# A change to a kernel

A Trainium2 kernel in raw Bass. Each change is traced through the code before it is run; then its result is given, and at the end why.

## The inputs

From the reference program:

~~~python
D_MODEL = 1024
BATCH = 1
SEQ = 512
DEPTH = 1
DEC_BATCH = 8
DEC_SEQ = 16
PAST_LEN = 128
CHUNK = 64
N_HEADS = 8
HEAD_DIM = 64
V_DIM = 2 * HEAD_DIM
QK_WIDTH = N_HEADS * 2 * HEAD_DIM
ATTN_WIDTH = N_HEADS * V_DIM
ATTN_SCALE = HEAD_DIM ** -0.5
Q_BLOCK = 128
C_CONV = D_MODEL
CONV_K = 31
SPLITS = [QK_WIDTH, 2 * QK_WIDTH, 2 * QK_WIDTH + ATTN_WIDTH, 2 * QK_WIDTH + ATTN_WIDTH + 2 * C_CONV]
W_IN_COLS = SPLITS[-1] + 2 * D_MODEL
PEER_HEADS = 8
N_KEYS = 128
N_EXPERTS = N_KEYS * N_KEYS
PEER_TOPK = 16
D_KEY = 256
D_KEY_HALF = D_KEY // 2
PEER_BLOCK = 128
EPS = 1e-6
NEG_INF = -1e30
kernel_name = "chunk_causal_diffattn_conformer_peer"
_drawn_inputs = setup_inputs
def setup_inputs(seed: int = 0) -> dict:
    key = jax.random.key(seed)
    ks = jax.random.split(key, 32)
    f32 = jnp.float32
    def nrm(k, shape, scale):
        return jax.random.normal(k, shape, f32) * scale
    L = DEPTH
    return {
        "x_prompt": nrm(ks[0], (BATCH, SEQ, D_MODEL), 1.0),
        "x_sample": nrm(ks[1], (DEC_BATCH, DEC_SEQ, D_MODEL), 1.0),
        "cache_k": nrm(ks[2], (L, DEC_BATCH, PAST_LEN, N_HEADS, 2, HEAD_DIM), 1.0),
        "cache_v": nrm(ks[3], (L, DEC_BATCH, PAST_LEN, N_HEADS, V_DIM), 1.0),
        "cache_conv": nrm(ks[4], (L, DEC_BATCH, CONV_K - 1, C_CONV), 1.0),
        "g_mix": 1.0 + nrm(ks[5], (L, D_MODEL), 0.02),
        "w_in": nrm(ks[6], (L, D_MODEL, W_IN_COLS), D_MODEL ** -0.5),
        "b_gate": nrm(ks[7], (L, 2 * D_MODEL), 0.01),
        "g_qn": 1.0 + nrm(ks[8], (L, HEAD_DIM), 0.02),
        "g_kn": 1.0 + nrm(ks[9], (L, HEAD_DIM), 0.02),
        "lam_q1": nrm(ks[10], (L, HEAD_DIM), 0.1),
        "lam_k1": nrm(ks[11], (L, HEAD_DIM), 0.1),
        "lam_q2": nrm(ks[12], (L, HEAD_DIM), 0.1),
        "lam_k2": nrm(ks[13], (L, HEAD_DIM), 0.1),
        "g_sub": 1.0 + nrm(ks[14], (L, V_DIM), 0.02),
        "w_attn_out": nrm(ks[15], (L, ATTN_WIDTH, D_MODEL), ATTN_WIDTH ** -0.5),
        "w_dw": nrm(ks[16], (L, CONV_K, 1, C_CONV), CONV_K ** -0.5),
        "b_dw": nrm(ks[17], (L, C_CONV), 0.01),
        "g_cln": 1.0 + nrm(ks[18], (L, C_CONV), 0.02),
        "b_cln": nrm(ks[19], (L, C_CONV), 0.01),
        "w_conv_out": nrm(ks[20], (L, C_CONV, D_MODEL), C_CONV ** -0.5),
        "w_out": nrm(ks[21], (L, D_MODEL, D_MODEL), D_MODEL ** -0.5),
        "g_ffn": 1.0 + nrm(ks[22], (L, D_MODEL), 0.02),
        "w_pq": nrm(ks[23], (L, D_MODEL, PEER_HEADS * D_KEY), D_MODEL ** -0.5),
        "sub_keys": nrm(ks[24], (L, PEER_HEADS, 2, N_KEYS, D_KEY_HALF), D_KEY_HALF ** -0.5),
        "expert_u": nrm(ks[25], (L, N_EXPERTS, D_MODEL), D_MODEL ** -0.5),
        "expert_v": nrm(ks[26], (L, N_EXPERTS, D_MODEL), PEER_HEADS ** -0.5),
    }
def setup_inputs(seed=0):
    import zlib
    import numpy as np
    out = dict(_drawn_inputs(seed))
    spreads = {}
    factors = {'b_gate': 6.527,
     'g_qn': 3.113,
     'lam_q1': 132.067,
     'g_sub': 37.352,
     'b_dw': 3.855,
     'g_cln': 43.871,
     'b_cln': 83.431,
     'lam_q2': 28.728,
     'g_ffn': 16.35,
     'lam_k2': 8.0}
    for name, (base, spread) in spreads.items():
        noise = np.random.default_rng([zlib.crc32(name.encode()), seed]).standard_normal(out[name].shape)
        drawn = base * np.exp(spread * noise) if base else spread * noise
        out[name] = __import__('jax').numpy.asarray(drawn.astype(out[name].dtype))
    for name, factor in factors.items():
        out[name] = (out[name] * factor).astype(out[name].dtype)
    return out
~~~

## The kernel

This version passes the check below. Parts that the changes do not touch are left out, as marked.

~~~python
import math
from contextlib import ExitStack
import concourse.bass as bass
from concourse import mybir
ALU = mybir.AluOpType
ACT = mybir.ActivationFunctionType
AX_X = mybir.AxisListType.X
F32 = mybir.dt.float32
U32 = mybir.dt.uint32
P = 128
D = 1024
DT = D // P
PROMPT = 512
TOK = 640
TILES = TOK // P
CHUNK = 64
HEADS = 8
DH = 64
STREAMS = 8
NEW = 16
PAST = 128
TAPS = 31
HIST = TAPS - 1
EPS = 1e-6
NEG = -1e30
SCALE = DH ** -0.5
LAMBDA_INIT = 0.8 - 0.6 * math.exp(-0.3 * 0)
PH = 8
TOPK = 16
NKEYS = 128
T_OF = (256, 256, STREAMS * NEW)
NT = (2, 2, 1)
FIRST_ROW = (0, 256, PROMPT)
# ... lines 34 to 42 stand in the diff
AUX = 27
ROOTS = 18
RZ = 19
GATHERS = TILES * PH * TOPK
PER_TILE = PH * TOPK
IDX_RING = 4
ROUTES = TILES * PH
C_GMIX, C_BGATE, C_BDW, C_GCLN, C_BCLN, C_GSUB, C_GQ, C_M, C_NM, C_EPS = 0, 8, 24, 32, 40, 48, 49, 51, 52, 53
C_I32, C_DW = 54, 86
COLS = C_DW + DT * TAPS
R_LAM, R_IOTA, R_GFFN = 0, 4 * DH, 4 * DH + TOPK
ROWS = R_GFFN
U_T = HIST + 256
U_S = HIST + NEW
def block_number(g, b):
    return BLOCKS * g + b
def emptied_by_act(b):
    return QK <= b < MERGE or (MERGE <= b < OUT and b % 2 == 0) or b >= PQ
def emptied(n):
    kind = emptied_by_act(n % BLOCKS)
    return sum(emptied_by_act(b % BLOCKS) == kind for b in range(n + 1))
def position(n):
# ... lines 65 to 72 left out
    return 16 * (at // W_RING + 1)
class Chain:
    def __init__(self, eng, sem):
        self.eng, self.sem, self.n = eng, sem, 0
    def did(self, instruction):
        self.n += 1
        instruction.then_inc(self.sem, 1)
    def settled(self):
        self.eng.wait_ge(self.sem, self.n)
    def restart(self):
        self.settled()
        self.eng.sem_clear(self.sem)
        self.n = 0
def chunks(g):
    return TAPS - DVE_TAPS[g]
def diags_before(g):
    return sum(DT * chunks(k) for k in range(g))
def taps_before(g):
    return sum(DT * DVE_TAPS[k] for k in range(g))
class Weave:
    def __init__(self, gather, search):
        self.gather, self.search = gather, search
# ... lines 95 to 104 stand in the diff
                if self.i == PER_TILE * (self.held + 1):
                    self.held += 1
                    self.due = self.i - HOLD
                else:
                    self.gather(self.i)
                    self.i += 1
            else:
                return
    def pay(self, cost):
        self.due += cost * GATHERS_PER_US
        self.go_on()
        self.due = min(self.due, self.i + 4.0)
    def close(self):
# ... lines 118 to 131 stand in the diff
    def part(self, f):
        self.parts[f.__name__] = f
        return f
    def __call__(self, name, *at):
        if name in self.parts:
            self.parts[name](*at)
def walk(do, gather, search, mark=None):
    weave = Weave(gather, search)
    pay = weave.pay
    def block(name, g, i, cost):
        for part in range(2):
            do(name, g, i, part)
            pay(cost / 2)
    for g in range(GROUPS):
        do("norm", g)
        pay(8)
        for j in range(DT):
            if j >= 1:
                do("glu_out", g, j - 1)
            block("glu", g, j, COST_GLU[g])
        for s in range(12):
            if s >= 4:
                do("heads", g, s - 4)
            if 3 <= s < 11:
                do("roots", g, s - 3)
            if s == 0:
                do("glu_out", g, DT - 1)
            elif s < 9:
                do("qk_out", g, s - 1)
# ... lines 161 to 181 stand in the diff
        do("lnsum", g)
        pay(2)
        for h in range(HEADS + 1):
            do("onorm", g, h)
            pay(COST_ONORM[g])
        do("lnsq", g)
        pay(4)
        for j in range(DT + 1):
            if j < DT:
                do("gates_out", g, j)
            if j >= 1:
                do("merge_out", g, j - 1)
            if j < DT:
                block("project", g, j, COST_GLU[g])
            if j + 1 < DT:
                block("gates", g, j + 1, COST_GLU[g])
        for i in range(5):
            if i >= 1:
                do("out_out", g, i - 1)
            if i < 4:
                block("out", g, i, COST_GLU[g])
        do("rows", g)
        pay(6)
        def scored(h):
            do("scores_out", g, h)
            weave.scored = PH * FIRST_TILE[g] + (h + 1 if h < PH - 1 else PH * NT[g])
        first = 0
        if g == 0:
            block("query", g, 0, 7)
            do("query_out", g, 0)
            do("scores", g, 0)
            scored(0)
            first = 1
        for h in range(first, PH + 3):
            if h - 3 >= first:
                scored(h - 3)
            if first <= h - 1 < PH:
                do("query_out", g, h - 1)
            if h < PH:
                block("query", g, h, COST_GLU[g])
            if first <= h - 2 < PH:
                do("scores", g, h - 2)
            pay(1)
# ... lines 225 to 244 left out
    slots, before = [], []
# ... lines 246 to 258 left out
def encoder(nc, ctx, x, xT, wts, keys_d, cols_d, rows_d, consts_d, caches, hist, exp_uv,
            y_p, y_s, k_p, v_p, c_p, k_s, v_s, c_s):
    def sb(name, n):
        return ctx.enter_context(nc.sbuf_tensor(name, [P, n], F32))
    def sem(name):
        return ctx.enter_context(nc.semaphore(name))
# ... lines 265 to 272 left out
    work, srch = sb("work", 3072), sb("srch", 1200)
    sq_r, rz_r = sb("sq", 2 * 512), sb("rz", 2 * 512)
    psum = ctx.enter_context(nc.psum_tensor("psum", [P, 8, 512], F32))
# ... lines 276 to 299 left out
    sq = [sq_r[:, s * 512:(s + 1) * 512] for s in range(2)]
    rz = [rz_r[:, s * 512:(s + 1) * 512] for s in range(2)]
    res = [res_r[:, 16 * n:16 * n + 16].rearrange("p (j c) -> p j c", j=4) for n in range(IDX_RING)]
    idx = [idx_r[:, 16 * n:16 * n + 16].bitcast(U32) for n in range(IDX_RING)]
    wst = [wst_r[:, s * 128:(s + 1) * 128].rearrange("p (j t) -> p j t", j=4) for s in range(2)]
    probs = [work[:, s * 1024:(s + 1) * 1024].rearrange("p (m k) -> p m k", m=2) for s in range(2)]
    diffT = [work[:, 2048 + s * 512:2560 + s * 512] for s in range(2)]
    sp_probs = [work[:, 1024 + s * 256:1280 + s * 256] for s in range(4)]
    sT = [work[:, 512 + s * 128:640 + s * 128].rearrange("p (n h q) -> p n h q", n=2, h=4) for s in range(2)]
    qs = [work[:, s * 512:(s + 1) * 512] for s in range(2)]
    sc_out = [work[:, 1024 + s * 512:1536 + s * 512] for s in range(2)]
    sc = [srch[:, s * 256:(s + 1) * 256].rearrange("p (m k) -> p m k", m=2) for s in range(2)]
    cand, cand2 = srch[:, 512:768], srch[:, 768:1024]
    sr = [srch[:, 768 + k * P:768 + (k + 1) * P] for k in range(2)]
    eq = [srch[:, 512 + 256 * k:768 + 256 * k].rearrange("p (k a) -> p k a", k=TOPK) for k in range(2)]
    tv = srch[:, 1024:1056].rearrange("p (h a) -> p h a", h=2)
    bs, ex = srch[:, 1056:1072], srch[:, 1072:1088]
    ij = [srch[:, 1088 + 16 * k:1104 + 16 * k] for k in range(2)]
    words = srch[:, 1120:1168].bitcast(U32)
    ti = words[:, 0:32].rearrange("p (h a) -> p h a", h=2)
    bj = words[:, 32:48]
    ab = [rows_t[:, 0:16].bitcast(U32), rows_t[:, 16:32].bitcast(U32)]
# ... lines 322 to 328 stand in the diff
    mx, nmx, den, rden = [[small[:, 8 + 8 * k + 4 * s:10 + 8 * k + 4 * s] for s in range(2)] for k in range(4)]
    s_mx, s_nmx, s_den = [[one(40 + 4 * k + s) for s in range(2)] for k in range(3)]
    s_rden = [small[:, 56 + 4 * s:58 + 4 * s] for s in range(2)]
    a_dot = [small[:, 64 + 4 * s:68 + 4 * s] for s in range(2)]
    a_act = [small[:, 72 + 4 * s:76 + 4 * s] for s in range(2)]
    w4 = small[:, 80:84]
    minus_lam, row_sign, gsub = lam[:, 4:5], lam[:, 5:6], lam[:, 7:8]
    col = lambda c: cols[:, c:c + 1]
    w_dw = cols[:, C_DW:C_DW + DT * TAPS].rearrange("p (c k) -> p c k", c=DT)
    eps = col(C_EPS)
    acc = psum[:, 0:2, :]
# ... lines 340 to 349 stand in the diff
    sc_stored, sc_landed = [[sem(f"{n}{s}") for s in range(2)] for n in ("sc_stored", "sc_landed")]
    w_landed = [sem(f"w_landed{s}") for s in range(W_RING)]
    uv_landed = [sem(f"uv_landed{s}") for s in range(SLOTS)]
    k_stored, v_stored, c_stored, y_stored = [sem(n) for n in ("k_stored", "v_stored", "c_stored", "y_stored")]
    hx_stored = [sem(f"hx_stored{n}") for n in range(TILES)]
    bd_zero, hist_zero, bd_ready, lam_sum, lam_exp, lam_ready = [sem(n) for n in (
        "bd_zero", "hist_zero", "bd_ready", "lam_sum", "lam_exp", "lam_ready")]
    blk_ps, blk_act, blk_dve = sem("blk_ps"), sem("blk_act"), sem("blk_dve")
    sq_ready, sq_used, aux_ps, aux_read, root_ready, rz_used = [sem(n) for n in ("sq_ready", "sq_used", "aux_ps", "aux_read", "root_ready", "rz_used")]
    xn_ready, gate_ready, tap, tail_kept, diag_made, diag_used, conv_ps, conv_added = [sem(n) for n in (
        "xn_ready", "gate_ready", "tap", "tail_kept", "diag_made", "diag_used", "conv_ps", "conv_added")]
    s_ps, s_max, s_exp, s_prob, s_pT, s_pTs, s_out, s_done = [sem("s_" + n) for n in (
        "logits", "max_ready", "exp_ready", "probs", "probsT_ps", "probsT", "out_ps", "out_done")]
    p_ps, p_max, p_exp, p_prob, p_pT, p_pTs, p_out, p_done, p_masked = [sem("p_" + n) for n in (
        "logits", "max_ready", "exp_ready", "probs", "probsT_ps", "probsT", "out_ps", "out_done", "masked")]
    s_masked = sem("s_masked")
    o_ready, y_cent, y_norm, y_ready, m_ready = [sem(n) for n in ("o_ready", "y_cent", "y_norm", "y_ready", "m_ready")]
    r_sq, r_ln, r_std, x2_ready, x2T_ps, x2T_done = [sem(n) for n in ("r_sq", "r_ln", "r_std", "x2_ready", "x2T_ps", "x2T_done")]
    sc_ready, best_ready, exp_ready, ig_ready, sp_ps, sp_done, idx_ready = [sem(n) for n in (
        "sc_ready", "best_ready", "gate_exp", "ig_ready", "sp_ps", "sp_done", "idx_ready")]
    dots, acted, diag_ready, v_used, y_done = [sem(n) for n in ("dots", "acted", "diag_ready", "v_used", "y_done")]
    dve_did = sem("dve_did")
# ... lines 372 to 411 left out
    def _(pool):
        nc.gpsimd.memset(u[:, :, 0:HIST], 0.0).then_inc(hist_zero, 1)
        def free(m):
# ... lines 415 to 421 left out
            elif SLOT[m] >= FIRST_SLOTS + 4:
                pool.wait_ge(blk_ps, GROUPS * BLOCKS)
            elif SLOT[m] >= FIRST_SLOTS + 2:
                pool.wait_ge(conv_added, GROUPS * DT)
                pool.wait_ge(c_stored, 32)
            elif SLOT[m] >= FIRST_SLOTS:
                pool.wait_ge(p_out, 32)
                pool.wait_ge(v_stored, 32)
        for i in range(GATHERS):
            tile, q = divmod(i, PER_TILE)
            h, c = divmod(q, TOPK)
# ... lines 433 to 440 left out
            if c == 0:
                pool.wait_ge(idx_ready, k + 1)
# ... lines 443 to 451 left out
    def _(pe):
# ... lines 453 to 458 left out
        def by_channel(n, g, part, rows_of, first=False):
            T = T_OF[g]
# ... lines 461 to 481 left out
        def aux_free(a):
            if 1 <= a % AUX <= 9:
                pe.wait_ge(aux_read, a)
            elif a >= 2:
                pe.wait_ge(aux_read, a - 1)
        def square_sum(a, s, n, weights):
            pe.wait_ge(sq_ready, s + 1)
            aux_free(a)
            nc.tensor.matmul(aux(a)[:, 0:n], weights, sq[s % 2][:, 0:n], start=True, stop=True).then_inc(aux_ps, 1)
        @front.part
        def norm(g):
            T, a = T_OF[g], AUX * g
            aux_free(a)
            if g >= 1:
                pe.wait_ge(x2T_done, FIRST_TILE[g])
            for c in range(DT):
                pe.wait_ge(sq_ready, SQUARES * g + c + 1)
                last = nc.tensor.matmul(aux(a)[:, 0:T], ones, sq[c % 2][:, 0:T], start=(c == 0), stop=(c == DT - 1)).then_inc(sq_used, 1)
            nc.tensor.matmul(aux(a)[:, 511:512], ones, ones[:, 0:1], start=True, stop=True).then_inc(aux_ps, 1)
        @front.part
        def glu(g, j, part):
            by_channel(block_number(g, GLU + j), g, part, xn[g], first=(j == 0))
        @front.part
        def sums(g, i):
            s = SQUARES * g + 8 + i
            a = AUX * g + 1 + i
            pe.wait_ge(sq_ready, s + 1)
            aux_free(a)
            nc.tensor.matmul(aux(a)[:, 0:2 * T_OF[g]], halves, sq[s % 2][:, 0:2 * T_OF[g]], start=True, stop=True).then_inc(aux_ps, 1)
        @front.part
        def qk(g, i, part):
            by_channel(block_number(g, QK + i), g, part, xn[g])
# ... lines 514 to 519 stand in the diff
                at = FIRST_CACHE + s
                if half == 0:
                    pe.wait_ge(w_landed[at % W_RING], landed_count(at))
                if n == 0:
                    pe.wait_ge(bd_ready, 2)
                    pe.wait_ge(head_ready, 8 * (LIVE + 1))
                    pe.wait_ge(blk_act, emptied(block_number(LIVE, V + 3)))
                    pe.wait_ge(aux_read, AUX * LIVE + 9)
                if n >= 2:
                    pe.wait_ge(s_exp, n - 1)
                for k in range(4):
                    h = 4 * half + k
                    lhsT = bd[:, s, 32 * h:32 * h + 32]
                    nc.tensor.matmul(s_lg[n % 2][32 * k:32 * k + 32, 0:P], lhsT, ck[at % W_RING][:, h, :], start=True, stop=True)
                    last = nc.tensor.matmul(s_lg[n % 2][32 * k:32 * k + 32, P:2 * P], lhsT, kT_s[:, h, :], start=True, stop=True)
                last.then_inc(s_ps, 1)
            def turn(n):
                pe.wait_ge(s_prob, n + 1)
                if n >= 2:
                    pe.wait_ge(s_pTs, n - 1)
                nc.tensor.transpose(s_T[n % 2][:, 0:P], sp_probs[n % 4][:, 0:P], ident)
                nc.tensor.transpose(s_T[n % 2][:, P:2 * P], sp_probs[n % 4][:, P:2 * P], ident).then_inc(s_pT, 1)
# ... lines 542 to 547 stand in the diff
                    h = 4 * half + k
                    out = s_o[:, k * NEW:(k + 1) * NEW]
# ... lines 550 to 555 stand in the diff
                turn(k - 2)
            if 3 <= k < 19:
                weighted(k - 3)
        def attend_prompt(g, k):
            base = 16 * g
            def logits(n):
                h, t = divmod(n, 2)
                keys_n = (2 * g + t + 1) * P
                if n == 0:
                    pe.wait_ge(head_ready, 8 * (g + 1))
                    pe.wait_ge(blk_act, emptied(block_number(g, V + 3)))
                    pe.wait_ge(aux_read, AUX * g + 9)
                for j in range(2):
                    part = slice(j * DH, (j + 1) * DH)
                    q = q_o[g][part, h, t * P:(t + 1) * P]
                    u = 2 * (base + n) + j
                    if u >= 3:
                        pe.wait_ge(p_exp, u - 2)
                    nc.tensor.matmul(p_lg(u)[:, 0:keys_n], q, kT[part, h, 0:keys_n], start=True, stop=True).then_inc(p_ps, 1)
            def turn(n):
                pe.wait_ge(p_prob, base + n + 1)
                if n >= 1:
                    pe.wait_ge(p_pTs, base + n)
                for c in range(2 * g + n % 2 + 1):
                    last = nc.tensor.transpose(p_T[:, c * P:(c + 1) * P], probs[n % 2][:, 0, c * P:(c + 1) * P], ident)
                last.then_inc(p_pT, 1)
            def weighted(n):
# ... lines 583 to 594 stand in the diff
                weighted(k - 3)
            if 2 <= k < 18:
# ... lines 597 to 604 stand in the diff
                attend_prompt(g, k)
# ... lines 606 to 611 stand in the diff
                pe.wait_ge(p_done, HEADS * (g + 1))
            aux_free(a)
            for j in range(DT):
                last = nc.tensor.matmul(aux(a)[:, 0:T_OF[g]], ones, y[g][:, j, :], start=(j == 0), stop=(j == DT - 1))
            last.then_inc(aux_ps, 1)
        @front.part
        def onorm(g, h):
            if h < HEADS:
                square_sum(AUX * g + 10 + h, SQUARES * g + 16 + h, T_OF[g], ones)
        @front.part
        def lnsq(g):
            a = AUX * g + 18
            aux_free(a)
            for j in range(DT):
                s = SQUARES * g + 24 + j
                pe.wait_ge(sq_ready, s + 1)
                nc.tensor.matmul(aux(a)[:, 0:T_OF[g]], ones, sq[s % 2][:, 0:T_OF[g]], start=(j == 0), stop=(j == DT - 1)).then_inc(sq_used, 1)
            nc.tensor.matmul(aux(a)[:, 511:512], ones, ones[:, 0:1], start=True, stop=True).then_inc(aux_ps, 1)
        @front.part
        def gates(g, j, part):
            by_channel(block_number(g, MERGE + 2 * j), g, part, xn[g])
        @front.part
# ... lines 634 to 646 left out
        def rows(g):
            for t in range(NT[g]):
                pe.wait_ge(x2_ready, tile_of(g, t) + 1)
                if t == 0:
                    pe.wait_ge(aux_read, AUX * g + RZ)
                else:
                    pe.wait_ge(x2T_done, tile_of(g, t))
                for k in range(DT):
                    last = nc.tensor.transpose(psum[:, 5 + k // 4, (k % 4) * P:(k % 4 + 1) * P], x2[g][:, t, k * P:(k + 1) * P], ident)
                last.then_inc(x2T_ps, 1)
        @front.part
        def query(g, h, part):
            if h == 0 and part == 0:
                pe.wait_ge(x2T_done, tile_of(g, NT[g] - 1) + 1)
            by_channel(block_number(g, PQ + h), g, part, xn[g])
        @front.part
        def scores(g, h):
            a = AUX * g + RZ + h
            T = T_OF[g]
            pe.wait_ge(blk_act, emptied(block_number(g, PQ + h)))
            pe.wait_ge(keys_in, 16 * (g + 1))
            aux_free(a)
            for t in range(NT[g]):
                for part in range(2):
                    last = nc.tensor.matmul(aux(a)[:, t * 256 + part * P:t * 256 + (part + 1) * P], qs[h % 2][:, part * T + t * P:part * T + (t + 1) * P],
                                            keys[:, h, part * P:(part + 1) * P], start=True, stop=True)
            last.then_inc(aux_ps, 1)
        def search(n, piece):
# ... lines 675 to 683 stand in the diff
                    last = nc.tensor.matmul(spread_ps[32 * a:32 * a + 32, j, :, :], ident[:, 32 * j:32 * j + 32], by_rank[:, a, :, :],
                                            start=True, stop=True)
            last.then_inc(sp_ps, 1)
        def gather(i):
            if i % 4 != 1 or i < 4:
                return
            k = i // 4 - 1
            pe.wait_ge(diag_ready, k + 1)
            if k % 32 == 0 and k > 0:
                pe.wait_ge(y_done, k // 32)
            for s in range(2):
                for j in range(4):
                    last = nc.tensor.matmul(psum[32 * j:32 * j + 32, s, :], wst[k % 2][:, j, :], uv[SLOT[item_of(4 * k + j)]][:, D + s * 512:D + (s + 1) * 512],
                                            start=(k % 32 == 0), stop=(k % 32 == 31))
            last.then_inc(v_used, 1)
        @front.part
        def conv(g, j, part):
            T, M = T_OF[g], chunks(g)
            if j == 0 and part == 0:
                if g == LIVE:
                    pe.wait_ge(hist_in, 16)
                elif g == 0:
                    pe.wait_ge(hist_zero, 1)
            pe.wait_ge(blk_dve, emptied(block_number(g, GLU + j)))
            if DT * g + j >= 1:
                pe.wait_ge(conv_added, DT * g + j)
            for m in range(M * part // TAP_PARTS, M * (part + 1) // TAP_PARTS):
                k = DVE_TAPS[g] + m
                d = diags_before(g) + M * j + m
                pe.wait_ge(diag_made, d + 1)
                src = u_s[:, j, :, k:k + NEW] if g == LIVE else u[:, j, k:k + T]
                nc.tensor.matmul(conv_sum[:, 0:T], diag[d % DIAGS], src, start=(m == 0), stop=(m == M - 1)).then_inc(diag_used, 1)
            if part == TAP_PARTS - 1:
# ... lines 717 to 719 left out
    def _(act):
        front = Front()
        act.wait_ge(lam_sum, 1)
        nc.scalar.activation(lam[:, 2:4], lam[:, 0:2], ACT.Exp).then_inc(lam_exp, 1)
        def square(s, src, n):
            if s >= 2:
# ... lines 726 to 728 left out
                elif r < 16:
                    act.wait_ge(aux_ps, AUX * before + 2 + r - 8)
                elif r < 24:
                    act.wait_ge(aux_ps, AUX * before + 11 + r - 16)
# ... lines 733 to 735 left out
        def root(g, i, n, scale):
            a, r = AUX * g + i, RZ * g + i
            act.wait_ge(aux_ps, a + 1)
            if r >= 2:
                act.wait_ge(rz_used, r - 1)
            nc.scalar.activation(rz[r % 2][:, 0:n], aux(a)[:, 0:n], ACT.Ln, scale=scale, bias=eps).then_inc(aux_read, 1)
            act.wait_ge(aux_read, a + 1)
            nc.scalar.activation(rz[r % 2][:, 0:n], rz[r % 2][:, 0:n], ACT.Exp, scale=-0.5).then_inc(root_ready, 1)
# ... lines 744 to 750 left out
        def glu_out(g, j):
            n = block_number(g, GLU + j)
            T = T_OF[g]
# ... lines 754 to 758 left out
        def qk_out(g, i):
            n = block_number(g, QK + i)
            T = T_OF[g]
# ... lines 762 to 771 left out
            elif g == LIVE:
# ... lines 773 to 775 left out
            nc.scalar.activation(dst, bank(n)[:, 0:2 * T].rearrange("p (h t) -> p h t", h=2), ACT.Copy, scale=col(C_GQ + i // 4)).then_inc(blk_act, 1)
# ... lines 777 to 780 left out
        def values_out(g, i):
# ... lines 782 to 789 left out
                nc.scalar.activation(v[:, first:first + 2, i * 256:(i + 1) * 256], bank(n)[:, 0:512].rearrange("p (i n) -> p i n", i=2),
                                     ACT.Copy).then_inc(blk_act, 1)
            if i == 3 and g == LIVE:
                act.wait_ge(head_ready, 8 * (g + 1))
                act.dma_start(k_s, xn_r[:, 1024:2048]).then_inc(k_stored, 16)
            if i == 3 and g == 1:
                act.wait_ge(head_ready, 8 * (g + 1))
                act.dma_start(k_p, kT_r[:, :]).then_inc(k_stored, 16)
            if i == 3:
                act.wait_ge(blk_act, emptied(n))
                if g == LIVE:
                    act.dma_start(v_s, v_s_r).then_inc(v_stored, 16)
                else:
                    act.dma_start(v_p[FIRST_ROW[g]:FIRST_ROW[g] + 256, :].rearrange("(i p) n -> p i n", p=P), v[:, first:first + 2, :]).then_inc(v_stored, 16)
                if g == LIVE:
                    act.wait_ge(blk_dve, emptied(block_number(g, GLU + 7)))
                    act.dma_start(c_s, us_r).then_inc(c_stored, 16)
            if i == 2 and g == LIVE:
                act.wait_ge(bd_zero, 1)
                act.wait_ge(head_ready, 8 * g + 4)
                for m in range(2):
                    part = slice(m * DH, (m + 1) * DH)
# ... lines 812 to 830 stand in the diff
                n = (2 * g + k % 2 + 1) * P
                act.wait_ge(p_max, base + k + 1)
                if k >= 2:
                    act.wait_ge(p_pT, base + k - 1)
                for j in range(2):
                    nc.scalar.activation(probs[k % 2][:, j, 0:n], p_lg(2 * (base + k) + j)[:, 0:n], ACT.Exp,
                                         bias=nmx[k % 2][:, j:j + 1], scale=SCALE, accum_out=den[k % 2][:, j:j + 1]).then_inc(p_exp, 1)
            if 2 <= k < 18:
                c = k - 2
                n = (2 * g + c % 2 + 1) * P
                act.wait_ge(p_pT, base + c + 1)
                if c >= 2:
                    act.wait_ge(p_out, base + c - 1)
                nc.scalar.activation(diffT[c % 2][:, 0:n], p_T[:, 0:n], ACT.Copy).then_inc(p_pTs, 1)
            if k >= 4 and k % 2 == 0:
                h = (k - 4) // 2
                act.wait_ge(p_out, base + 2 * h + 2)
                nc.scalar.activation(q_o[g][:, h, :], p_o[:, 0:256], ACT.Copy).then_inc(p_done, 1)
        @front.part
        def attend(g, k):
            if g == LIVE:
                attend_streams(k)
            else:
                attend_prompt(g, k)
# ... lines 855 to 860 stand in the diff
        @front.part
        def onorm(g, h):
            if h == 0:
                if g == LIVE:
                    act.wait_ge(s_done, 16)
                else:
                    act.wait_ge(p_done, 8 * (g + 1))
            if h < HEADS:
                square(SQUARES * g + 16 + h, q_o[g][:, h, :], T_OF[g])
            if h >= 1:
                root(g, 9 + h, T_OF[g], 1.0 / P)
        @front.part
        def lnsq(g):
            T = T_OF[g]
            for j in range(DT):
                act.wait_ge(y_cent, DT * g + j + 1)
                square(SQUARES * g + 24 + j, y[g][:, j, :], T)
            root(g, 18, T, 1.0 / D)
            for j in range(DT):
                act.wait_ge(y_norm, DT * g + j + 1)
                nc.scalar.activation(y[g][:, j, :], y[g][:, j, :], ACT.Silu, bias=col(C_BCLN + j), scale=col(C_GCLN + j)).then_inc(y_ready, 1)
        @front.part
        def gates_out(g, j):
            n = block_number(g, MERGE + 2 * j)
            T = T_OF[g]
# ... lines 886 to 888 left out
            nc.scalar.activation(sq[j % 2][:, 0:T], bank(n)[:, 0:T], ACT.Sigmoid, bias=col(C_BGATE + j))
            nc.scalar.activation(sq[j % 2][:, T:2 * T], bank(n)[:, T:2 * T], ACT.Sigmoid, bias=col(C_BGATE + DT + j)).then_inc(blk_act, 1)
        @front.part
        def rows(g):
            act.wait_ge(blk_dve, emptied(block_number(g, OUT + 3)))
            for t in range(NT[g]):
# ... lines 895 to 897 left out
                nc.scalar.activation(x2[g][:, t, :], h_t[g][:, t, :], ACT.Square, accum_out=ss).then_inc(r_sq, 1)
# ... lines 899 to 901 left out
                nc.scalar.activation(hstd, ss, ACT.Ln, scale=1.0 / D, bias=eps).then_inc(r_ln, 1)
                act.wait_ge(r_ln, n + 1)
                nc.scalar.activation(rstd, hstd, ACT.Exp, scale=-0.5).then_inc(r_std, 1)
# ... lines 905 to 908 left out
                for c in range(2):
                    last = nc.scalar.activation(xn[g][:, 4 * c:4 * c + 4, t * P:(t + 1) * P], psum[:, 5 + c, :].rearrange("p (c t) -> p c t", c=4), ACT.Copy)
                last.then_inc(x2T_done, 1)
        @front.part
        def query_out(g, h):
            n = block_number(g, PQ + h)
            T = T_OF[g]
            act.wait_ge(blk_ps, n + 1)
            if h >= 2:
                act.wait_ge(aux_ps, AUX * g + RZ + h - 1)
            nc.scalar.activation(qs[h % 2][:, 0:2 * T], bank(n)[:, 0:2 * T], ACT.Copy).then_inc(blk_act, 1)
        @front.part
        def scores_out(g, h):
            a = AUX * g + RZ + h
            n = 8 * g + h
            act.wait_ge(aux_ps, a + 1)
            if n >= 2:
                act.wait_ge(sc_stored[n % 2], 16 * (n // 2))
# ... lines 927 to 929 left out
            act.dma_start(scs[h, :, FIRST_TILE[g]:FIRST_TILE[g] + NT[g], :], sc_out[h % 2][:, 0:NT[g] * 256].rearrange("p (t k) -> p t k", t=NT[g])
                          ).then_inc(sc_stored[n % 2], 16)
        def search(n, piece):
            tile, h = divmod(n, PH)
            if piece == 0:
                stored = 8 * (tile // 2) + h
                act.wait_ge(sc_stored[stored % 2], 16 * (stored // 2 + 1))
                if n >= 2:
                    act.wait_ge(best_ready, n - 1)
                act.dma_start(sc[n % 2].rearrange("p m k -> p (m k)"), scs[h, :, tile, :]).then_inc(sc_landed[n % 2], 16)
            elif piece == 3:
                act.wait_ge(best_ready, n + 1)
                nc.scalar.activation(ex, bs, ACT.Exp, bias=nb, accum_out=esum).then_inc(exp_ready, 1)
        def gather(i):
            tile, q = divmod(i, PER_TILE)
            if i % 4 == 0 and i > 0:
                k = i // 4 - 1
                act.wait_ge(dots, 4 * k + 4)
                if k >= 2:
                    act.wait_ge(diag_ready, k - 1)
                nc.scalar.activation(a_act[k % 2], a_dot[k % 2], ACT.Gelu_apprx_tanh).then_inc(acted, 1)
            if q == 0 and tile < TILES:
                act.wait_ge(hx_stored[tile], 32)
                if tile >= 1:
                    act.wait_ge(dots, PER_TILE * tile)
                for a in range(4):
                    act.dma_start(xs[32 * a:32 * a + 32, :, :], hx[tile * P:(tile + 1) * P, D:2 * D].rearrange("(j t) n -> t j n", j=4)).then_inc(xs_in, 16)
            if (q == 7 and tile >= 1) or i == GATHERS + 1:
                act.wait_ge(y_done, tile)
# ... lines 959 to 967 stand in the diff
                if d >= DIAGS:
                    act.wait_ge(diag_used, d - DIAGS + 1)
                nc.scalar.activation(diag[d % DIAGS], ident, ACT.Copy, scale=w_dw[:, j, k:k + 1]).then_inc(diag_made, 1)
        @front.part
        def conv(g, j, part):
            if j == DT - 1 and part == TAP_PARTS - 1 and g == 1:
                act.wait_ge(blk_dve, emptied(block_number(g, GLU + 7)))
                act.dma_start(c_p.rearrange("p (c t) -> p c t", c=DT), u[:, :, 256:256 + HIST]).then_inc(c_stored, 16)
        walk(front, gather, search)
    @block.vector
    def _(dve):
        front = Front()
        steps = Chain(dve, dve_did)
        did, settled = steps.did, steps.settled
        dve.wait_ge(consts_in, 48)
        for k in range(2):
            did(nc.vector.tensor_tensor(lam_tmp[:, k * DH:(k + 1) * DH], rows_t[:, 2 * k * DH:(2 * k + 1) * DH],
                                        rows_t[:, (2 * k + 1) * DH:(2 * k + 2) * DH], ALU.mult))
        did(nc.vector.tensor_scalar(gsub, col(C_GSUB), 1.0 - LAMBDA_INIT, None, ALU.mult))
        settled()
        nc.vector.tensor_reduce(lam[:, 0:2], lam_tmp.rearrange("p (k d) -> p k d", k=2), AX_X, ALU.add).then_inc(lam_sum, 1)
        dve.wait_ge(lam_exp, 1)
        did(nc.vector.tensor_scalar(lam[:, 6:7], lam[:, 3:4], -LAMBDA_INIT, None, ALU.add))
# ... lines 991 to 998 left out
        def norm(g):
            T = T_OF[g]
            steps.restart()
            if g == LIVE:
                dve.wait_ge(aux_ps, AUX * g)
# ... lines 1004 to 1011 left out
        def glu_out(g, j):
            n = block_number(g, GLU + j)
            T = T_OF[g]
# ... lines 1015 to 1027 left out
        def heads(g, i):
            T = T_OF[g]
# ... lines 1030 to 1033 left out
            elif g == LIVE:
# ... lines 1035 to 1037 left out
            nc.vector.tensor_tensor(dst, dst, r, ALU.mult).then_inc(head_ready, 1)
            dve.wait_ge(head_ready, 8 * g + i + 1)
            dve.sem_inc(rz_used, 1)
        def add_sum(g, j):
            dve.wait_ge(conv_ps, DT * g + j + 1)
            dve.wait_ge(tap, taps_before(g) + DVE_TAPS[g] * (j + 1))
            nc.vector.tensor_tensor(y[g][:, j, :], y[g][:, j, :], conv_sum[:, 0:T_OF[g]], ALU.add).then_inc(conv_added, 1)
        @front.part
        def conv_end(g):
            add_sum(g, DT - 1)
        @front.part
        def conv(g, j, part):
            T = T_OF[g]
# ... lines 1051 to 1056 left out
            for k in range(DVE_TAPS[g] * part // TAP_PARTS, DVE_TAPS[g] * (part + 1) // TAP_PARTS):
# ... lines 1058 to 1061 left out
                else:
                    dve.wait_ge(tap, taps_before(g) + DVE_TAPS[g] * j + k)
                    nc.vector.scalar_tensor_tensor(dst, src, w, dst, ALU.mult, ALU.add).then_inc(tap, 1)
            if j == DT - 1 and part == TAP_PARTS - 1 and g == 0:
                nc.vector.tensor_copy(tails, u[:, :, 256:256 + HIST]).then_inc(tail_kept, 1)
        def attend_streams(k):
            if 3 <= k < 19:
                n = k - 3
                dve.wait_ge(s_pT, n + 1)
                if n >= 2:
                    dve.wait_ge(s_out, n - 1)
                nc.vector.tensor_reduce(sT[n % 2].rearrange("p n h q -> p (n h) q"), s_T[n % 2].rearrange("p (h m q) -> p h q m", h=8, m=2),
                                        AX_X, ALU.add).then_inc(s_pTs, 1)
            if 1 <= k <= 16:
                n = k - 1
                dve.wait_ge(s_exp, n + 1)
                did(nc.vector.reciprocal(s_rden[n % 2][:, 0:1], s_den[n % 2]))
# ... lines 1079 to 1081 left out
                nc.vector.tensor_scalar(sp_probs[n % 4], sp_probs[n % 4], s_rden[n % 2][:, 1:2], None, ALU.mult).then_inc(s_prob, 1)
            if k < 16:
                s = k // 2
                dve.wait_ge(s_ps, k + 1)
                lg = s_lg[k % 2]
# ... lines 1087 to 1094 left out
                nc.vector.tensor_scalar(s_nmx[k % 2], s_mx[k % 2], -SCALE, None, ALU.mult).then_inc(s_max, 1)
        def attend_prompt(g, k):
# ... lines 1097 to 1107 left out
            if k < 16:
# ... lines 1109 to 1118 left out
                nc.vector.tensor_scalar(nmx[k % 2], mx[k % 2], -SCALE, None, ALU.mult).then_inc(p_max, 1)
# ... lines 1120 to 1128 left out
        def lnsum(g):
            r, T = RZ * g + 9, T_OF[g]
            dve.wait_ge(conv_added, DT * (g + 1))
            dve.wait_ge(aux_read, AUX * g + 10)
# ... lines 1133 to 1145 left out
        def lnsq(g):
            T = T_OF[g]
# ... lines 1148 to 1154 left out
        def merge_out(g, j):
            n = block_number(g, MERGE + 2 * j + 1)
            T = T_OF[g]
            if j == 0 and g == 0:
                dve.wait_ge(tail_kept, 1)
            elif j == 0 and g == 1:
# ... lines 1161 to 1184 left out
        def search(n, piece):
            s = sc[n % 2]
            if piece == 1:
# ... lines 1188 to 1194 left out
            elif piece == 2:
# ... lines 1196 to 1201 left out
                did(nc.vector.tensor_tensor(cand.rearrange("p (a b) -> p a b", a=TOPK), tv[:, 0, :, None].to_broadcast([P, TOPK, TOPK]),
                                            tv[:, 1:2, :].to_broadcast([P, TOPK, TOPK]), ALU.add))
# ... lines 1204 to 1207 left out
            elif piece == 3:
# ... lines 1209 to 1216 left out
            elif piece == 4:
                settled()
                did(nc.vector.tensor_scalar(ab[0], bj, 4, None, ALU.logical_shift_right))
                did(nc.vector.tensor_scalar(ab[1], bj, TOPK - 1, None, ALU.bitwise_and))
                settled()
                for k in range(2):
                    did(nc.vector.tensor_tensor(eq[k], ab[k][:, :, None].to_broadcast([P, TOPK, TOPK]),
                                                iota16[:, None, :].to_broadcast([P, TOPK, TOPK]), ALU.is_equal))
                settled()
                for k in range(2):
                    did(nc.vector.tensor_tensor(eq[k], eq[k], ti[:, k:k + 1, :].to_broadcast([P, TOPK, TOPK]), ALU.mult))
# ... lines 1228 to 1239 left out
            elif piece == 5:
                dve.wait_ge(sp_ps, n + 1)
                nc.vector.tensor_copy(res[n % IDX_RING], spread_ps[:, :, 1, :]).then_inc(sp_done, 1)
                nc.vector.tensor_copy(idx[n % IDX_RING].rearrange("p (j c) -> p j c", j=4), spread_ps[:, :, 0, :]).then_inc(idx_ready, 1)
        def gather(i):
            tile, q = divmod(i, PER_TILE)
            if i % 4 == 0 and i > 0:
# ... lines 1247 to 1249 left out
                dve.wait_ge(sp_done, n + 1)
# ... lines 1251 to 1277 left out
def lay_out(inp):
# ... lines 1279 to 1289 left out
    row = np.concatenate([inp[n][0] for n in ("lam_q1", "lam_k1", "lam_q2", "lam_k2")] + [np.arange(TOPK, dtype=f), inp["g_ffn"][0]])
# ... lines 1291 to 1293 left out
    cut = lambda w, o, n: w[:, o:o + n]
# ... lines 1295 to 1333 left out
~~~

## The check

Each version is built for the chip and then run in the instruction-level simulator with its race detector on. The run must end, and the outputs must be finite and agree with the reference within bounds. A version can fail by a data race, a semaphore race, a deadlock, NaN or inf, wrong values, a read of memory that it has not written, or a refusal by the build. The simulator fills memory that was never written with NaN and refuses most reads of bytes that still belong to an earlier tile. The race detector takes semaphore waits and drains, with what follows from them, as order. Queue order serves between TensorE's matmuls and transposes, except in the row-tile case below; on another engine it does not order a compute instruction's write after an earlier compute instruction's read, whatever the distance. It also counts as data races, when nothing orders them, two engines on one PSUM bank and 32-partition quadrant, reads included; two matmuls from different row tiles of one tiling mode into one bank and quadrant; and two Pool instructions in which different Q7 cores both read or both write the same 16 partitions, the cores being counted from each operand's start partition. A wait on an engine's compute instruction covers its earlier compute instructions. Most reads of SBUF or PSUM bytes last written under another tensor's name are refused, padding included.

## Change 1, to the kernel above

~~~diff
--- before.py
+++ after.py
@@ -34,9 +34,9 @@
 FIRST_TILE = (0, 2, 4)
 GROUPS = 3
 LIVE = 2
-DVE_TAPS = (21, 7, 7)
-TAP_PARTS = 3
-DIAGS = 24
+DVE_TAPS = (14, 7, 7)
+TAP_PARTS = 2
+DIAGS = 16
 GLU, QK, V, MERGE, OUT, PQ, BLOCKS = 0, 8, 16, 20, 36, 40, 48
 W_RING = 3
 SQUARES = 32
@@ -95,10 +95,12 @@
         self.i, self.due, self.held = 0, 0.0, 0
         self.scored, self.route, self.piece = 0, 0, 0
     def go_on(self):
+        pieces = 0
         while True:
-            if self.route < self.scored and self.i >= TOPK * (self.route - 2) + 3 * self.piece - 3:
+            if self.route < self.scored and pieces < 2 and self.i >= TOPK * (self.route - 2) + 3 * self.piece - 3:
                 self.search(self.route, self.piece)
                 self.piece += 1
+                pieces += 1
                 if self.piece == PIECES:
                     self.route, self.piece = self.route + 1, 0
             elif self.i < min(int(self.due), TOPK * self.route):
@@ -118,14 +120,14 @@
         while self.i < GATHERS:
             self.due = self.i + 1
             self.go_on()
-GATHERS_PER_US = 0.42
+GATHERS_PER_US = 0.40
 HOLD = 5
 COST_GLU = (7, 7, 5)
-COST_CONV = (10, 10, 7)
-COST_ATTEND = (5, 5, 4)
+COST_CONV = (5, 5, 4)
+COST_ATTEND = (5, 6, 6)
 COST_ONORM = (1.5, 1.5, 1)
 PIECES = 6
-ATTEND_STEPS = (19, 19, 20)
+ATTEND_STEPS = (19, 19, 19)
 class Front:
     def __init__(self):
         self.parts = {}
@@ -161,21 +163,22 @@
             else:
                 do("values_out", g, s - 9)
             if s < 8:
-                do("diags", g, s)
                 block("qk", g, s, COST_GLU[g])
-                for part in range(TAP_PARTS):
-                    do("conv", g, s, part)
-                    pay(COST_CONV[g] / TAP_PARTS)
             else:
-                if s == 8:
-                    do("conv_end", g)
                 block("values", g, s - 8, COST_GLU[g])
             if 2 <= s < 10:
                 do("sums", g, s - 2)
         do("values_out", g, 3)
         for s in range(ATTEND_STEPS[g]):
+            if s < 2 * DT and s % 2 == 0:
+                do("diags", g, s // 2)
             do("attend", g, s)
             pay(COST_ATTEND[g])
+            if s < 2 * DT:
+                do("conv", g, s // 2, s % 2)
+                pay(COST_CONV[g])
+            elif s == 2 * DT:
+                do("conv_end", g)
         if mark:
             mark(("attended", g), weave.i)
         block("gates", g, 0, COST_GLU[g])
@@ -322,7 +325,7 @@
     ig = [rows_t[:, 32 + 32 * s:64 + 32 * s] for s in range(4)]
     iota16 = rows_t[:, R_IOTA:R_IOTA + TOPK]
     gffn = work[:, 0:D]
-    diag = [work[:, P * n:P * (n + 1)] for n in range(DIAGS)]
+    diag = [x[:, P * n:P * (n + 1)] for x in (sq_r, rz_r) for n in range(DIAGS // 2)]
     lam_tmp = work[:, 0:2 * DH]
     one = lambda k: small[:, k:k + 1]
     ss, hstd, rstd, nb, esum, er = [one(k) for k in range(6)]
@@ -340,10 +343,10 @@
     bank = lambda n: psum[:, 2 + n % 3, :]
     aux = lambda a: psum[:, 5 + (0 if 1 <= a % AUX <= 8 else a % 2), :]
     conv_sum = psum[:, 6, :]
-    s_lg, s_T = [psum[:, b, 0:256] for b in (5, 6)], [psum[:, b, 0:256] for b in (2, 3)]
-    s_o = psum[:, 4, 0:64]
+    s_lg, s_T = [psum[:, b, 0:256] for b in (4, 5)], [psum[:, b, 0:256] for b in (2, 3)]
+    s_o = psum[:, 7, 256:320]
     p_lg = lambda u: psum[:, 2 + u % 3, :]
-    p_T, p_o = psum[:, 5, :], psum[:, 6, :]
+    p_T, p_o = psum[:, 5, :], psum[:, 7, 256:512]
     spread_ps = psum[:, 7, 0:32].rearrange("p (j k c) -> p j k c", j=4, k=2)
     keys_in, gffn_in, head_ready = sem("keys_in"), sem("gffn_in"), sem("head_ready")
     consts_in, hist_in, xT_in, x_in, xs_in = [sem(n) for n in ("consts_in", "hist_in", "xT_in", "x_in", "xs_in")]
@@ -514,6 +517,13 @@
         @front.part
         def values(g, i, part):
             by_token(block_number(g, V + i), g, part, xn[g])
+        in_7 = {"spreads": 0, "heads": 0, "streams": 0}
+        def spread_read():
+            pe.wait_ge(sp_done, in_7["spreads"])
+            pe.wait_ge(idx_ready, in_7["spreads"])
+        def output_read():
+            pe.wait_ge(p_done, in_7["heads"])
+            pe.wait_ge(s_done, in_7["streams"])
         def attend_streams(k):
             def logits(n):
                 s, half = divmod(n, 2)
@@ -542,6 +552,7 @@
             def weighted(n):
                 s, half = divmod(n, 2)
                 pe.wait_ge(s_pTs, n + 1)
+                spread_read()
                 if n >= 1:
                     pe.wait_ge(s_done, n)
                 for k in range(4):
@@ -550,6 +561,7 @@
                     nc.tensor.matmul(out, cv[(FIRST_CACHE + s) % W_RING][:, h, :], sT[n % 2][:, 0, k, :], start=True, stop=False)
                     last = nc.tensor.matmul(out, v_s_r[:, h * P:(h + 1) * P], sT[n % 2][:, 1, k, :], start=False, stop=True)
                 last.then_inc(s_out, 1)
+                in_7["streams"] += 1
             if k < 16:
                 logits(k)
             if 2 <= k < 18:
@@ -583,12 +595,14 @@
                 h, t = divmod(n, 2)
                 tiles = 2 * g + t + 1
                 pe.wait_ge(p_pTs, base + n + 1)
-                if t == 0 and h >= 1:
+                spread_read()
+                if t == 0:
                     pe.wait_ge(p_done, 8 * g + h)
                 for c in range(tiles):
                     last = nc.tensor.matmul(p_o[:, t * P:(t + 1) * P], v[:, c, h * P:(h + 1) * P], diffT[n % 2][:, c * P:(c + 1) * P],
                                             start=(c == 0), stop=(c == tiles - 1))
                 last.then_inc(p_out, 1)
+                in_7["heads"] += t
             if k < 16:
                 logits(k)
             if 3 <= k < 19:
@@ -597,8 +611,6 @@
                 turn(k - 2)
         @front.part
         def attend(g, k):
-            if k == 0:
-                pe.wait_ge(conv_added, DT * (g + 1))
             if g == LIVE:
                 attend_streams(k)
             else:
@@ -606,6 +618,7 @@
         @front.part
         def lnsum(g):
             a = AUX * g + 9
+            pe.wait_ge(conv_added, DT * (g + 1))
             if g == LIVE:
                 pe.wait_ge(s_done, 16)
             else:
@@ -675,9 +688,9 @@
             if piece != PIECES - 1:
                 return
             pe.wait_ge(ig_ready, n + 1)
-            if n >= 1:
-                pe.wait_ge(sp_done, n)
-                pe.wait_ge(idx_ready, n)
+            spread_read()
+            output_read()
+            in_7["spreads"] += 1
             by_rank = ig[n % 4].rearrange("p (k c a) -> p a k c", k=2, c=4)
             for j in range(4):
                 for a in range(4):
@@ -812,19 +825,19 @@
                     nc.scalar.activation(bd_r.rearrange("p (s h m q) -> p s h m q", s=STREAMS, h=HEADS, m=2)[part, :, :, m, :],
                                          q_o[g].rearrange("p h (s q) -> p s h q", s=STREAMS)[part], ACT.Copy).then_inc(bd_ready, 1)
         def attend_streams(k):
-            if k >= 4:
-                n = k - 4
+            if k < 16:
+                act.wait_ge(s_max, k + 1)
+                if k >= 4:
+                    act.wait_ge(s_pT, k - 3)
+                nc.scalar.activation(sp_probs[k % 4], s_lg[k % 2], ACT.Exp, bias=s_nmx[k % 2], scale=SCALE, accum_out=s_den[k % 2]).then_inc(s_exp, 1)
+            if k >= 3 and k < 19:
+                n = k - 3
                 s, half = divmod(n, 2)
                 act.wait_ge(s_out, n + 1)
                 if n == 0:
                     act.wait_ge(bd_ready, 2)
                 nc.scalar.activation(q_o[LIVE][:, 4 * half:4 * half + 4, NEW * s:NEW * (s + 1)], s_o.rearrange("p (h q) -> p h q", h=4),
                                      ACT.Copy).then_inc(s_done, 1)
-            if k < 16:
-                act.wait_ge(s_max, k + 1)
-                if k >= 4:
-                    act.wait_ge(s_pT, k - 3)
-                nc.scalar.activation(sp_probs[k % 4], s_lg[k % 2], ACT.Exp, bias=s_nmx[k % 2], scale=SCALE, accum_out=s_den[k % 2]).then_inc(s_exp, 1)
         def attend_prompt(g, k):
             base = 16 * g
             if k < 16:
@@ -855,6 +868,7 @@
         @front.part
         def lnsum(g):
             a, r, T = AUX * g + 9, RZ * g + 9, T_OF[g]
+            act.wait_ge(diag_used, diags_before(g + 1))
             act.wait_ge(aux_ps, a + 1)
             act.wait_ge(rz_used, r - 1)
             nc.scalar.activation(rz[r % 2][:, 0:T], aux(a)[:, 0:T], ACT.Copy, scale=1.0 / D).then_inc(aux_read, 1)
@@ -959,9 +973,9 @@
                 act.dma_start(y_s if tile == TILES else y_p[(tile - 1) * P:tile * P, :], uv[SLOT[h_item(tile - 1)]][:, 0:D]).then_inc(y_stored, 16)
         @front.part
         def diags(g, j):
-            if j == 0 and g > 0:
-                for s in range(2):
-                    act.wait_ge(sc_stored[s], 64 * g)
+            if j == 0:
+                act.wait_ge(head_ready, 8 * (g + 1))
+                act.wait_ge(aux_ps, AUX * g + 9)
             for m in range(chunks(g)):
                 k = DVE_TAPS[g] + m
                 d = diags_before(g) + chunks(g) * j + m
~~~

### Trace

1. Hunks in order.
 - Constants: `DVE_TAPS` 21→14 for group 0, `TAP_PARTS` 3→2, `DIAGS` 24→16.
 - `go_on`: at most two search pieces per call. Rate 0.42→0.40, conv and attend costs changed, live attend steps 20→19.
 - `walk`: diags and conv move from the qk phase into the attend phase.
 - `diag`: from `work` to `sq_r` and `rz_r`.
 - PSUM: `s_lg` on banks 4, 5; `s_o` and `p_o` in bank 7 beside `spread_ps`.
 - PE: `in_7` counts, `spread_read`, `output_read`; the `conv_added` wait moves from attend to lnsum.
 - ACT: exp before output copy in `attend_streams`; `diag_used` wait in lnsum; in `diags`, the `sc_stored` waits go, and `head_ready` and `aux_ps` waits come.

2. Space for the ring: `sq_r` and `rz_r` hold 1024 words each, so 8 + 8 slots of 128 words. That gives exactly 16, with no growth.

3. Is sq/rz still read when diags overwrite it? `act.wait_ge(aux_ps, AUX * g + 9)` covers norm plus the eight `sums` matmuls, the last PE readers of sq. `act.wait_ge(head_ready, 8 * (g + 1))` covers the DVE readers of rz. Afterwards ACT waits `diag_used, diags_before(g + 1)` before lnsum writes rz, and the onorm squares come later on ACT. This closes.

4. Ring smaller than one column: `chunks(0)` is 31-14 = 17 against 16 slots. Can diags(0,0) hang? Its d=16 waits `diag_used` ≥ 1. PE needs only attend(0,0) before conv(0,0,0), and `logits(0)` has u=0,1 with no `p_exp` wait. PE then takes d=0 and signals. At j=3 (s=6), d=67 waits `diag_used` ≥ 52, the first matmul of conv(0,3,0). PE attend(0,6) needs `p_exp` ≥ 11 (12 given by steps 0-5), `p_pTs` ≥ 4 (given through ACT step 5) and `p_prob` ≥ 5. None needs ACT step 6. At j=7 the same offsets hold. No cycle among the printed lines.

5. Does PE conv(g,j,0) waiting `conv_added` ≥ 8g+j meet a DVE that adds later? The call of `add_sum` inside DVE conv is in lines left out. Added in part 0, it closes; the printed lines do not decide otherwise.

6. Bank 7: can spread and attention output collide? A spread matmul waits `spread_read()` and `output_read()`, so ACT has copied every completed head. The next `weighted` waits `sp_done` and `idx_ready`, so DVE has read every spread. A spread between t=0 and t=1 is read by DVE before t=1 is written, and ACT reads `p_o` only after t=1. Thus ACT and DVE never read the bank together. Each accumulation group is issued contiguously, so a spread's start flag splits no open group, as the Trainium skill's PSUM page requires. Group 2's `s_o` over `p_o`: lnsum(1) waited `p_done` 16 on PE. This closes.

7. Other banks. Attend(g,0) on PE waits `aux_read` ≥ AUX*g+9, which frees banks 5 and 6. `blk_act` through V+3 frees banks 2-4. lnsum waits all `conv_added` before bank 6 serves aux again. `s_lg[n % 2]` reuse waits `s_exp` ≥ n-1. Live step 18 does weighted(15) and the ACT copy n=15, so 19 steps suffice.

8. The removed wait: `act.wait_ge(sc_stored[s], 64 * g)`. Whom did it protect? `sc_out` is work[1024:2048], read by the DMA `act.dma_start(scs[h, ...], sc_out[h % 2]...)`. scores_out for n waits only 16*(n//2), so a group's last two stores are left open by it. Later ACT writes the same bytes: probs[1] = work[1024:2048] in group 1, `sp_probs` = work[1024:2048] in group 2. Diags no longer touch `work`, but these writes do. The DMA is asynchronous; issuing it from ACT does not order a later ACT write after its read. The other printed wait is search piece 0: `sc_stored[stored % 2], 16 * (stored // 2 + 1)`, `stored = 8 * (tile // 2) + h`.

9. Group 1, run by hand. Stores 6 and 7 are covered by routes 6 and 7, whose piece 0 needs i ≥ 61 and i ≥ 77. Before the first score, `due` is capped at 4 with route 0. During group 0's queries: after h=1, i=4, due 4.4; h=2 due 7.6; h=3 10.8; h=4 14.0; h=5 17.2; h=6 20.4; h=7 23.6; h=8-10 end at 24.8. Group 1 pays norm 8, glu 56, qk and values 84: 148*0.40 = 59.2, so due is 84.0. Two pieces per call keep up. Search(7,0) is therefore met on ACT at i=77, before attend(1,1), and together with search(6,0) gives `sc_stored` 64 on both. Group 1 closes, by schedule.

10. Group 2. Stores 14 and 15 bring each semaphore to 128, and the first routes to wait for that are 22 and 23: i ≥ 16*20-3 = 317 and 333. An upper bound for due at attend(2,0), from 84.0:
 - attend(1): 16*(6+5)+3*6 = 194, giving 77.6.
 - gates 7, lnsum 2, onorm 13.5, lnsq 4, project 56, gates 49, out 28, rows 6: 165.5, giving 66.2.
 - queries 56+11 = 67, giving 26.8.
 - group 2 norm 8, glu 40, qk and values 60: 108, giving 43.2.

 The sum is 297.8. The hold at i=128 (`due = i - HOLD`) and the next at 256 only lower it. So i < 317, and neither search(22,0) nor search(23,0) has been issued. The strongest search wait possible is route 20 (i ≥ 285): `sc_stored[0]` ≥ 112, which store 12 meets.

11. Consequence: at attend(2,0) ACT writes `sp_probs[0]` = work[1024:1280] after `s_max` ≥ 1. Store 14 reads `sc_out[0]` = work[1024:1536]. scores_out(1,7) waited only `sc_stored[1]` ≥ 112, scores_out(1,6) only `sc_stored[0]` ≥ 112. The new waits in diags(2,0), `head_ready` 24 and `aux_ps` 63, follow compute, not this DMA. Likewise `sp_probs[2]` = work[1536:1792] at k=2 meets store 15. Could another DMA's completion serve? Some ACT lines before this point are left out; no printed one supplies 128.

12. Elapsed time makes the stores land long before, so values are likely right, but the detector asks for ordering. The finding is a likely unordered ACT write after a DMA read of SBUF `work`. Step 5's hidden placement is only a possible hang. Ring, banks and counts otherwise close. The forecast is a data race in group 2's stream attention, with the remaining doubt lying in omitted lines.

Verdict before the run: it fails with a data race (chance of passing: 22 in 100).

### Result

The version deadlocked.

~~~text
DeadlockException: Deadlock detected!
simulate(): machine quiescent with 49 timeline(s) still parked — deadlock:
  core 0 I-11361: parked on SemWait { wait: SyncWait { sync_type: semaphore, id: 160, ant_name: Some("diag_used"), wait_mode: sem_ge_imm, wait_value: Some(137), wait_reg: None }, receive_overhead_ns: 8 }
  core 0 I-14952: parked on SemWait { wait: SyncWait { sync_type: semaphore, id: 200, ant_name: Some("acted"), wait_mode: sem_ge_imm, wait_value: Some(21), wait_reg: None }, receive_overhead_ns: 11 }
  core 0 I-200: parked on SemWait { wait: SyncWait { sync_type: semaphore, id: 146, ant_name: Some("blk_ps"), wait_mode: sem_ge_imm, wait_value: Some(69), wait_reg: None }, receive_overhead_ns: 0 }
[cut]
~~~

## Trying a fix

`diag_used` ≥ 137 is ACT's wait for d=152: 152-16+1, group 1 starting at 136, so `diags(1, 0)` at m=16. Its release is PE's first matmul of `conv(1, 0, 0)`. PE's preceding `pay` holds i=84 and 85; `gather(85)` waits `diag_ready` ≥ 21, likely from DVE, whose line is `acted` ≥ 21. ACT signals that in `gather(84)`, behind `diags(1, 0)`: a cycle. Moving diags before attend, with 24 matrices against `DIAGS = 16`, set it off. The `blk_ps` line likely only follows. Group 0 has no gathers there; group 2 repeats the slip. Making each part's 8, 9 or 12 matrices at its own step needs no ring space. Trace step 11's race may remain behind it, so the `sc_stored` waits return.

~~~diff
--- before.py
+++ after.py
@@ -171,6 +171,6 @@
         do("values_out", g, 3)
         for s in range(ATTEND_STEPS[g]):
-            if s < 2 * DT and s % 2 == 0:
-                do("diags", g, s // 2)
+            if s < 2 * DT:
+                do("diags", g, s // 2, s % 2)
             do("attend", g, s)
             pay(COST_ATTEND[g])
@@ -973,9 +973,12 @@
                 act.dma_start(y_s if tile == TILES else y_p[(tile - 1) * P:tile * P, :], uv[SLOT[h_item(tile - 1)]][:, 0:D]).then_inc(y_stored, 16)
         @front.part
-        def diags(g, j):
-            if j == 0:
+        def diags(g, j, part):
+            if j == 0 and part == 0:
                 act.wait_ge(head_ready, 8 * (g + 1))
                 act.wait_ge(aux_ps, AUX * g + 9)
-            for m in range(chunks(g)):
+                if g > 0:
+                    for s in range(2):
+                        act.wait_ge(sc_stored[s], 64 * g)
+            for m in range(chunks(g) * part // TAP_PARTS, chunks(g) * (part + 1) // TAP_PARTS):
                 k = DVE_TAPS[g] + m
                 d = diags_before(g) + chunks(g) * j + m
~~~

No part exceeds 16 matrices, so every `diag_used` wait counts matmuls of an earlier step, before any gather or search of the present one. The order of d is unchanged, and PE's conv uses the same bounds. `sc_stored` 64 and 128 are complete counts of stores already issued, and order the `work` writes. The risk left is a further fault in omitted lines, such as slot planning for gathers that wait for `conv_added`; it weighs moderately. Chance of passing: 77 in 100.

The patched version passed the check.

The run confirms that building each column in two parts removes the deadlock; the patched version was not run on a chip. That DVE raises `diag_ready` only after its `acted` wait is read from names and from the message, since the DVE lines that would show it are left out. That half cures the fault and gives up some of ACT's lead in making diagonals. The restored `sc_stored` waits are more order than this deadlock needs. "Trace step 11's race may remain behind it" is a guess at left-out lines: no run reported that race.

## Why change 1 failed

The rule comes from the code's semaphore arithmetic: ACT may fill ahead only what the 16 slots hold before PE's first use. Before the change, `DIAGS = 24` held a whole column of 24, so its waits counted uses in earlier columns alone. The `qk` block and its pays already stood between `diags` and `conv`, but no `diag_used` wait reached past them.

A chip would hang too: the waits are circular, and the Trainium skill's tensor-engine page calls ACT and DVE strict FIFO.

The trace in hindsight. Step 4 went wrong. It ran only group 0, where 17 diagonals meet 16 slots and no gather is issued because no route has been scored, then ended "No cycle among the printed lines." Group 1's 24 against 16 was never tried. PE was assumed to go straight from `attend` to `conv`, although `walk` prints `pay(COST_ATTEND[g])` between them. Step 9 had already put due at 84.0 by the end of the values blocks; adding 6*0.40 gives 86.4, which puts two gathers in exactly that `pay`.

Steps 10 to 12 predicted a race on `sc_out` in group 2. The deadlock came first, and the patched version restores the `sc_stored` waits, so neither run shows such a race. Step 12's "Ring, banks and counts otherwise close" was false of the ring, for it carried step 4's error on.

To carry over. When a ring becomes smaller than the batch one engine fills before its next duty, run every group's batch size and follow the consumer through all work woven in before its first use. If that work needs the filling engine's later instructions, the ring wait closes a cycle.
